# A change to a kernel

A Trainium2 kernel in raw Bass. Each change is traced through the code before it is run; then its result is given, and at the end why.

## The inputs

From the reference program:

~~~python
D_MODEL = 1024
BATCH = 1
SEQ = 1024
DEPTH = 1
HEAD_A = 64
N_HEADS_A = 8
C_A = N_HEADS_A * HEAD_A
R_DECAY = 64
R_ICLR = 64
R_VRES = 32
GN_EPS = HEAD_A * 1e-5
C_B = 512
CONV_W = 3
C_C = 512
POOL_WINDOWS = (2, 4, 8, 16)
N_POOL_GROUPS = 4
G_C = C_C // N_POOL_GROUPS
N_BRANCH = 3
BRANCH_W = 512
NORM_EPS = 1e-6
N_RWKV_IN = 4 * C_A + R_DECAY + R_ICLR
N_CONV_IN = 4 * C_B
N_POOL_IN = 2 * C_C
N_GATE_IN = N_BRANCH * D_MODEL
N_IN = N_RWKV_IN + N_CONV_IN + N_POOL_IN + N_GATE_IN
N_META = 16
CHUNK = 64
META_PAD = (-N_META) % CHUNK
N_FGROUPS = 4
FGROUP_DIM = 128
F_WIDTH = N_FGROUPS * FGROUP_DIM
N_HEADS = 8
HEAD_DK = 128
HEAD_DV = 128
QK_WIDTH = N_HEADS * HEAD_DK
V_WIDTH = N_HEADS * HEAD_DV
QKV_WIDTH = 2 * QK_WIDTH + V_WIDTH
CONV_K = 5
SPLIT_SIZES = (F_WIDTH, QKV_WIDTH, V_WIDTH, 4 * N_HEADS, D_MODEL, D_MODEL)
IN_WIDTH = sum(SPLIT_SIZES)
N_GROUPS = 8
EXPERTS_PER_GROUP = 8
N_EXPERTS = N_GROUPS * EXPERTS_PER_GROUP
TOP_K = 2
D_EXPERT = 256
def setup_inputs(seed=0):
    out = dict(first_inputs(seed))
    for name, value in second_inputs(seed + 1).items():
        if name != "x":
            out[name + "_2"] = value
    return out
def setup_inputs(seed=0):
    import zlib
    import numpy as np
    out = dict(_drawn_inputs(seed))
    spreads = {}
    factors = {'rwkv_w_up': 8.0,
     'rwkv_a0': 3.107,
     'rwkv_gn_b': 4.422,
     'a_log_bwd_2': 2.744,
     'out_norm_g_2': 3.628,
     'b_router_group_2': 17.89,
     'b_router_expert_2': 23.167}
    for name, (base, spread) in spreads.items():
        noise = np.random.default_rng([zlib.crc32(name.encode()), seed]).standard_normal(out[name].shape)
        drawn = base * np.exp(spread * noise) if base else spread * noise
        out[name] = jnp.asarray(drawn.astype(out[name].dtype))
    for name, factor in factors.items():
        out[name] = (out[name] * factor).astype(out[name].dtype)
    return out
~~~

## The kernel

This version passes the check below. Parts that the changes do not touch are left out, as marked.

~~~python
from contextlib import ExitStack, nullcontext
import numpy as np
import concourse.bass as bass
from concourse import mybir
F32 = mybir.dt.float32
I32 = mybir.dt.int32
F32R = mybir.dt.float32r
ALU = mybir.AluOpType
ACT = mybir.ActivationFunctionType
AX = mybir.AxisListType
ds = bass.ds
P = 128
D = 1024
KT = D // P
EPS = 1e-6
SEQ = 1024
N_META = 16
# ... lines 18 to 40 left out
ROWS = 104
NCH = LEN // ROWS
# ... lines 43 to 70 left out
    def __init__(self, eng, sem, base=0):
        self.eng, self.sem, self.base, self.n = eng, sem, base, 0
# ... lines 73 to 77 left out
    def __init__(self, sem, keys):
        self.sem, self.keys, self.n = sem, keys, len(keys)
        self.value = {k: i + 2 for i, k in enumerate(keys)}
        assert len(self.value) == self.n
        self.done = 0
# ... lines 83 to 95 left out
    def __init__(self, program):
        self.program = program
        self.place = next(program)
# ... lines 99 to 102 left out
class Stage:
    def __init__(self, nc, ctx, name):
        self.nc, self.ctx, self.name, self.taken = nc, ctx, name, []
        if ctx:
            ctx.callback(self.give_back)
    def adopt(self, opening):
        self.taken += opening.sems.taken
# ... lines 110 to 112 left out
    def sb(self, name, shape, dt=F32):
        return self.ctx.enter_context(self.nc.sbuf_tensor(f"{self.name}_{name}_sb", shape, dt))
    def ps(self, name, shape, dt=F32):
        return self.ctx.enter_context(self.nc.psum_tensor(f"{self.name}_{name}_ps", shape, dt))
    def sem(self, name):
        self.taken.append(self.nc.alloc_semaphore(name=f"{self.name}_{name}"))
        return self.taken[-1]
    def sems(self, name, n=2):
        return [self.sem(f"{name}{k}") for k in range(n)]
class Projection:
    def __init__(self, nc, ctx, name, kept, n_tok, w, dst):
        st = Stage(nc, ctx, name)
        self.h_hi, self.h_lo = kept
        self.w, self.dst = w.rearrange("(k p) n -> p k n", p=P), dst
        self.pcs = pieces(n_tok)
        self.w_sb = st.sb("w", [P, 2, KT, P])
        self.w_hi = st.sb("w_hi", [P, 2, KT, P], F32R)
        self.w_lo = st.sb("w_lo", [P, 2, KT, P], F32R)
        self.o_sb = st.sb("o", [P, 2, n_tok])
        self.w_ld = st.sems("w_loaded")
        self.w_hi_rdy = st.sem("w_hi_ready")
        self.w_split = st.sem("w_split")
        self.mm_done = st.sem("product_done")
        self.evac = st.sem("evacuated")
        self.stored = st.sems("stored")
        self.next = 0
# ... lines 139 to 150 left out
class Stretch:
    def __init__(self, stream, turns, *ranges):
        self.stream, self.turns = stream, turns
        self.h_hi, self.h_lo, self.w, self.dst, self.pcs = stream.h_hi, stream.h_lo, stream.w, stream.dst, stream.pcs
        self.w_sb, self.w_hi, self.w_lo, self.o_sb = stream.w_sb, stream.w_hi, stream.w_lo, stream.o_sb
        self.w_ld, self.w_hi_rdy, self.w_split = stream.w_ld, stream.w_hi_rdy, stream.w_split
        self.mm_done, self.evac, self.stored = stream.mm_done, stream.evac, stream.stored
        self.tiles = [(column + u * P, n * P) for column, n in ranges for u in range(n)]
        self.per = len(self.tiles)
        assert self.per % 2 == 0 or turns == 1
        self.base = stream.next
        stream.next += turns * self.per
    def bank_in(self, st):
        bank = st.ps("tile_bank", [P, 2, len(self.pcs), 512])
# ... lines 165 to 174 left out
    def load(self, sp, i, u, width=P, column=None):
        s = self.place(u)
        sp.wait_ge(self.w_split, self.number(i, u) + 1)
        at = self.column_of(i, u, width) if column is None else slice(column, column + width)
        sp.dma_start(self.w_sb[:, s, :, 0:width], self.w[:, :, at]).then_inc(self.w_ld[s], 16)
# ... lines 180 to 253 left out
    def wait_tiles_before(self, eng):
        for tile in (self.base - 2, self.base - 1):
            self.stream.wait_stored(eng, tile)
# ... lines 257 to 285 stand in the diff
        block = ctx.enter_context(nc.Block())
        for tiles, _, _ in stretches:
            tiles.psum = lambda s, n: bank[:, 4 * s + n, :]
        extra = beside(st, ident, bank, x_in, xn_rdy, n_tiles) if beside else None
        def each_tile(eng, step, peel=False):
            if extra:
                at = 0
                for tiles, width, after in stretches:
# ... lines 294 to 309 left out
        first, first_width, _ = stretches[0]
        early = range(min(2, len(first.pcs) - 1))
        whole = [-(-(a + m) // rows) for a, m in (first.pcs[n] for n in early)]
# ... lines 313 to 327 stand in the diff
                tiles.load(sp, i, u + 1, column=after)
# ... lines 329 to 331 left out
            if more:
# ... lines 333 to 346 stand in the diff
            for t in range(n_tiles):
# ... lines 348 to 351 left out
                if t + AHEAD < n_tiles:
                    act.wait_ge(ssq_rdy, t + AHEAD - 1)
# ... lines 354 to 363 left out
        def _(dve):
            stream.begin_split(dve)
            def scale(t):
                dve.wait_ge(rstd_rdy, t + 1)
                if t >= AHEAD:
                    dve.wait_ge(tr_done, t - AHEAD + 1)
# ... lines 370 to 376 stand in the diff
                dve.wait_ge(hi_rdy, t + 1)
# ... lines 378 to 381 left out
                if t + AHEAD < n_tiles:
                    scale(t + AHEAD)
# ... lines 384 to 388 left out
            each_tile(dve, split_next)
# ... lines 390 to 396 stand in the diff
                pool.tensor_tensor(rstd[:rows, t:t + 1], ms[:rows, t:t + 1], rms_cols[:rows, 1:2], ALU.pow).then_inc(rstd_rdy, 1)
        @block.tensor
        def _(pe):
            stream.begin_product(pe)
            pe.wait_ge(consts, 32)
            steps = [(n, k) for n in early for k in range(KT)]
            per_tile = -(-len(steps) // (n_tiles - whole[0] - 1))
# ... lines 404 to 426 left out
            def multiply(tiles, i, u, width, after, at):
                begun = len(early) if tiles is first and isinstance(i, int) and i == u == 0 else 0
                tiles.product(pe, i, u, width, between=(lambda n: more.upto((at, n))) if more else None, begun=begun)
            each_tile(pe, multiply, peel=True)
def conv_branch(nc, pT, conv_w, ybT, tiles):
    with ExitStack() as ctx:
        st = Stage(nc, ctx, "conv")
# ... lines 434 to 448 left out
        stored = st.sems("stored")
        block = ctx.enter_context(nc.Block())
        src = pT[CONV_AT:CONV_AT + N_CONV_IN, :].rearrange("(q r) t -> r q t", q=4)
# ... lines 452 to 468 left out
        def _(act):
            def gate(j):
# ... lines 471 to 510 left out
def pool_branch(nc, pT, pool_w, pool_scale, inv_cnt_d, ycT, tiles, opening):
    with ExitStack() as ctx:
        st = Stage(nc, ctx, "pool")
        tiles.bank_in(st)
        G = len(POOL_WINDOWS)
# ... lines 516 to 519 left out
        scale = st.sb("scale", [P, G])
# ... lines 521 to 536 left out
        stored = st.sem("stored")
# ... lines 538 to 569 left out
            def finish(g):
                dve.wait_ge(silu, g + 1)
                dve.wait_ge(mixed, g + 1)
                for h in range(2):
                    last = dve.scalar_tensor_tensor(o[:, g, h * 512:(h + 1) * 512], ps[:, g % 2, h, :], scale[:, g:g + 1],
                                                    sz[:, g, h * 512:(h + 1) * 512], ALU.mult, ALU.mult)
                last.then_inc(out_rdy, 1)
# ... lines 577 to 613 left out
        st = Stage(nc, ctx, "prep")
# ... lines 615 to 620 left out
        raw = st.sb("rkvz", [P, 4, 1 + N])
# ... lines 622 to 645 left out
        cst = st.sem("consts_loaded")
# ... lines 647 to 658 left out
        root = st.sem("root_ready")
# ... lines 660 to 662 left out
        stored = st.sem("stored")
        block = ctx.enter_context(nc.Block())
        src = pT[0:4 * C_BR, :].rearrange("(q r) t -> r q t", q=4)
# ... lines 666 to 803 left out
    def __init__(self, nc, ctx, ar_d, bk_d, v_d):
        st = Stage(nc, ctx, "scan_opening")
        self.ar = st.sb("ar", [P, self.SLOTS, CT, 2, RC])
        self.bk = st.sb("bk", [P, self.SLOTS, CT, 2, RC])
        self.v = st.sb("v", [P, self.SLOTS, CT, RC])
        self.ar_v = ar_d.rearrange("(p c) n w -> c n p w", c=P)
        self.bk_v = bk_d.rearrange("(p c) n w -> c n p w", c=P)
        self.v_v = v_d.rearrange("(p c) (n t) -> c n p t", c=P, t=RC)
        self.ld = st.sems("chunk_loaded", self.SLOTS)
    def load(self, sp, c):
        q = c % self.SLOTS
        for dst, src in ((self.ar, self.ar_v), (self.bk, self.bk_v)):
            sp.dma_start(dst[:, q, :, :, :].rearrange("c p w t -> c p (w t)"),
                         src[:, c:c + 1, :, :].rearrange("c n p w -> c (n p) w")).then_inc(self.ld[q], 16)
        sp.dma_start(self.v[:, q, :, :], self.v_v[:, c:c + 1, :, :].rearrange("c n p t -> c (n p) t")).then_inc(self.ld[q], 16)
# ... lines 819 to 825 left out
        st = Stage(nc, ctx, "scan")
# ... lines 827 to 830 left out
        S = st.sb("S", [P, 2, NP, RC])
# ... lines 832 to 843 left out
        bank = st.ps("bank", [P, 8, 512])
        TILE_B, A_B, B_B, R_B = 0, 2, 4, 6
        tiles.psum = lambda s, n: bank[:, TILE_B + n, :]
        cst = st.sem("consts_loaded")
# ... lines 848 to 851 left out
        stored = st.sems("y_stored")
# ... lines 853 to 855 left out
        order = [("gb",), ("nT",), ("tok",), ("v",), ("gk",), ("NT", 1), ("gv",)]
# ... lines 857 to 885 left out
        here = lambda p, h: h
# ... lines 887 to 1118 left out
                    dr.step(v.tensor_tensor(S[:, 1 - s, :, :], S[:, 1 - s, :, :], wc[:, :, c:c + 1].broadcast_to([P, NP, RC]), ALU.mult), "S")
# ... lines 1120 to 1228 left out
        st = self.sems = Stage(nc, None, "merge")
        self.w = w.rearrange("(k p) d -> p k d", p=P)
        at = MERGE_AT
        def placed(name, shape, dt=F32):
            nonlocal at
            at += 4 * int(np.prod(shape))
            return nc.alloc_sbuf_tensor_at(f"merge_{name}_sb", [P, *shape], dt, offset=at - 4 * int(np.prod(shape)))
# ... lines 1236 to 1245 left out
        self.ya_stored = st.sem("ya_stored")
    def load(self, eng, yT):
        for k in range(CT):
            eng.dma_start(self.y_lo[:, k, :].bitcast(F32), yT[k * P:(k + 1) * P, :]).then_inc(self.y_ld[k], 16)
        for s in range(2):
            eng.dma_start(self.wb[:, s, :, :], self.w[:, :, s * P:(s + 1) * P]).then_inc(self.w_ld[s], 16)
def rwkv_finish(nc, yT_d, bonus_d, sz_d, gn_w, gn_b, blockmean_d, gn_eps_d, yaT, tiles, merge, ybT):
    with ExitStack() as ctx:
        st = Stage(nc, ctx, "fin")
# ... lines 1255 to 1267 left out
        cst = st.sem("consts_loaded")
# ... lines 1269 to 1276 left out
        root = st.sem("root_ready")
# ... lines 1278 to 1281 left out
        rows = lambda j: slice(j * P, (j + 1) * P)
# ... lines 1283 to 1371 left out
        def _(dve):
# ... lines 1373 to 1402 left out
            for j in range(CT):
                if j == 2:
# ... lines 1405 to 1411 stand in the diff
    n_tiles = n_tok // rows
    kts = [w.shape[0] // P for w, _ in branches]
    with ExitStack() as ctx:
        st = Stage(nc, ctx, name)
        if ready_first:
            st.adopt(ready_first)
        KY = sum(kts)
        N0 = 1 if begun is not None else 0
        J0 = kts[0] if ready_first else sum(kts[:N0])
        RAW = 5 if router else 6
        if experts:
# ... lines 1423 to 1430 stand in the diff
        else:
# ... lines 1432 to 1438 stand in the diff
        neghalf = st.sb("neghalf", [P, 1])
        ssq = st.sb("ssq", [P, 2, 2])
        ms = st.sb("ms", [P, 2])
        rstd = st.sb("rstd", [P, 2])
# ... lines 1443 to 1450 left out
        def y_low(j):
            return ready_first.y_lo[:, j, :] if ready_first and j < J0 else y_lo[:, ready(j), :]
# ... lines 1453 to 1456 left out
        def wo_lo(k):
# ... lines 1458 to 1473 stand in the diff
            ident = st.sb("ident", [P, P])
            rms_cols = st.sb("rms_cols", [P, 2])
# ... lines 1476 to 1487 left out
            r_gain, junk = acc[:, 0:D], tmp[:, 0:D]
# ... lines 1489 to 1511 left out
        bank = st.ps("bank", [P, 8, 512])
# ... lines 1513 to 1546 left out
        gain_ld = st.sem("gain_loaded")
        neghalf_ld = st.sem("neghalf_loaded")
        stg_hi_rdy = st.sem("staged_high_ready")
        wo_ld = st.sems("w_out_loaded", KT)
        wb_ld = st.sems("unit_weights_loaded")
        gate_ld = st.sems("unit_gate_loaded")
        sig = st.sem("sigmoid_ready")
        prod = st.sem("product_done")
# ... lines 1555 to 1561 left out
        o_done = st.sem("out_product_done")
        r_ld = st.sems("resid_loaded")
        ssq_rdy = st.sem("ssq_ready")
# ... lines 1565 to 1573 stand in the diff
        number = lambda n, i, s: 2 * i + (n * KT + s)
        pair_loads = lambda n, i: i * 16 + (n * KT // 2 * 16 + 16)
        gate_at = (J0, J0 + 2) if ready_first else (KT - 2, KT + 2)
# ... lines 1577 to 1579 left out
        def units(eng, step, first=True, opened=None, behind_first=None, spare=None):
# ... lines 1581 to 1605 left out
        def _(sp):
# ... lines 1607 to 1611 left out
            def load_unit(unit, behind):
# ... lines 1613 to 1616 left out
                sp.dma_start(gate[:, s, :], gates[n][column(i, s), :]).then_inc(gate_ld[s], 16)
            def load_consts():
                if copy:
                    sp.dma_start(*copy).then_inc(copied, 16)
                if post_gain is not None:
                    sp.dma_start(gain[:, :], post_gain.rearrange("(a d) -> a d", a=1).broadcast_to([P, D])).then_inc(gain_ld, 16)
                sp.dma_start(neghalf[:, :], neghalf_d).then_inc(neghalf_ld, 16)
                if router:
                    for dst, src in router_loads:
                        sp.dma_start(dst, src).then_inc(rt_ld, 16)
            for q in range(2 if N0 else 0):
                sp.sem_inc(wb_ld[q], N0 * KT // 2 * 16)
                sp.sem_inc(gate_ld[q], N0 * KT // 2 * 16)
# ... lines 1630 to 1635 stand in the diff
            if router:
                sp.wait_ge(merged, KT)
# ... lines 1638 to 1641 left out
            def load_res(i, s):
                sp.wait_ge(stored[s], i * 16 + 16)
                sp.dma_start(res[:rows, s, :], resid_in[ds(i * (2 * rows) + s * rows, rows), :]).then_inc(r_ld[s], 16)
            for s in range(2):
                load_res(0, s)
            if experts:
                experts.load_consts(sp)
                sp.wait_ge(prod, n_units + 2)
# ... lines 1650 to 1665 stand in the diff
            pe.sem_inc(prod, N0 * KT + 2)
            def multiply(unit, behind):
                n, i, s = unit
                opening = isinstance(i, int) and (n, i, s) == (N0, 0, 0)
                closing = behind is None
                pe.wait_ge(wb_split, number(*unit) + 3)
                if not opening or ready_first:
# ... lines 1673 to 1715 left out
            turns = n_tiles // 2
# ... lines 1717 to 1744 left out
        def _(act):
# ... lines 1746 to 1796 left out
            def store_out(i, s):
                act.wait_ge(o_rdy, 2 * i + s + 3)
                act.dma_start(resid_out[ds(i * (2 * rows) + s * rows, rows), :], res[:rows, s, :]).then_inc(stored[s], 16)
# ... lines 1800 to 1807 left out
            def norm(i, s, take_before):
                store_out(i, s)
                act.activation(junk[:rows, :], res[:rows, s, :], ACT.Square, scale=D ** -0.5, accum_out=r_ssq[:rows, s:s + 1]).then_inc(sq_rdy, 1)
                take_before()
                act.wait_ge(hn_rdy, 2 * i + s + 1)
# ... lines 1813 to 1828 stand in the diff
                norm(1, 0, lambda: take_hnT(0, 1, first=True))
                norm(1, 1, lambda: take_hnT(1, 0))
                with act.Fori(0, turns - 2) as i:
                    norm(i + 2, 0, lambda: take_hnT(i + 1, 1))
                    norm(i + 2, 1, lambda: take_hnT(i + 2, 0))
# ... lines 1834 to 1841 stand in the diff
                pool.sem_inc(y_split_pool, by_pool(J0))
# ... lines 1843 to 1848 left out
            for k in range(KT):
                if on_pool(k):
                    place_free(pool, k)
                    pool.wait_ge(wo_ld[k], 16)
                    pool.wait_ge(wo_hi_rdy, k + 1)
# ... lines 1854 to 1863 stand in the diff
                    for s in range(2):
                        pool.wait_ge(sq_rdy, 2 * i + s + 1)
                        pool.tensor_tensor(r_ms[:rows, s:s + 1], r_ssq[:rows, s:s + 1], rms_cols[:rows, 0:1], ALU.add).then_inc(r_ms_rdy, 1)
                        pool.wait_ge(r_ms_rdy, 2 * i + s + 1)
                        pool.tensor_tensor(r_rstd[:rows, s:s + 1], r_ms[:rows, s:s + 1], rms_cols[:rows, 1:2], ALU.pow).then_inc(r_rstd_rdy, 1)
        @block.vector
        def _(dve):
            dve.sem_inc(used, N0 * KT + 2)
            dve.sem_inc(o_rdy, 2)
# ... lines 1873 to 1980 left out
            def finish(i, s):
# ... lines 1982 to 2035 left out
            turns = n_tiles // 2
            if not router:
                with dve.Fori(0, turns - 1) as i:
# ... lines 2039 to 2046 stand in the diff
                    stage(1, s)
# ... lines 2048 to 2051 left out
                with dve.Fori(0, turns - 2) as i:
# ... lines 2053 to 2064 left out
def heads_qkv(nc, p2T, taps_d, ones_d, eps_d, qT_d, kT_d, vT_d, tiles, opening):
    with ExitStack() as ctx:
        st = Stage(nc, ctx, "qkv")
# ... lines 2068 to 2085 left out
        bank = st.ps("bank", [P, 2, 512])
        cst = st.sem("consts_loaded")
# ... lines 2088 to 2090 left out
        stored = st.sem("stored")
# ... lines 2092 to 2099 left out
        src = p2T[QKV_AT:Z_AT, :].rearrange("(q r) t -> r q t", q=3)
# ... lines 2101 to 2227 left out
def fourier_and_decays(p2T, tile_stored, chan_d, fold_d, yfT, alog_d, dtb_d, dirs_d, chunk_mask_d, gc_d, tot_d, etot_d, sc_d):
    def beside(st, ident, bank, x_in, x_used, n_x):
        N, H, Q = LEN, LEN // 2, LEN // 4
        G = F_W // P
# ... lines 2232 to 2272 left out
        stored = st.sem("decays_stored")
        n_ld = 16 * 8
        rows = p2T[AB_AT:GF_AT, :].rearrange("(d w h) t -> w d h t", d=2, w=2)
# ... lines 2276 to 2287 left out
        order = (SE, CE, SO, CO)
# ... lines 2289 to 2480 left out
    def __init__(self, nc, ctx, gc_d, etot_d, sc_d, dmask_d, strict_d, ident_d, eye_d, gout_d):
        st = Stage(nc, ctx, "dlt_opening")
        R, N = ROWS, LEN
        self.gc_d, self.etot_d, self.sc_d = gc_d, etot_d, sc_d
        self.ident = st.sb("ident", [P, P])
        self.dmask = st.sb("dmask", [R, 2, R])
        self.strict = st.sb("strict", [R, R])
        self.gout = st.sb("gout", [P, 1])
        self.eye = st.sb("eye_blocks", [P, 64])
        self.gcr = st.sb("gcr", [R, 2, N])
        self.sc = st.sb("sc", [R, 4, 2, 6, NCH])
        self.et = st.sb("etot", [P, 4, 2, NCH])
        self.consts = ((self.dmask[:, :, :], dmask_d), (self.ident[:, :], ident_d), (self.strict[:, :], strict_d),
                       (self.gout[:, :], gout_d), (self.eye[:, :], eye_d))
        self.cst = st.sem("consts_loaded")
        self.gs_ld = st.sem("decays_loaded")
# ... lines 2497 to 2502 left out
    def load(self, sp):
        for dst, src in self.consts:
            sp.dma_start(dst, src).then_inc(self.cst, 16)
        for d in range(2):
            self.load_decays(sp, 0, d)
def delta_scan(nc, p2T, qT_d, kT_d, vT_d, opening, ydT, first_branch, first_gates, merged, next_raw):
# ... lines 2509 to 2512 left out
    rows = (slice(0, CA), slice(CA, R))
    PLACES = 3 * NCH
    with ExitStack() as ctx:
        st = Stage(nc, ctx, "dlt")
        ident, dmask, strict, gout, eye = opening.ident, opening.dmask, opening.strict, opening.gout, opening.eye
        gcr, sc, et = opening.gcr, opening.sc, opening.et
        cst, gs_ld = opening.cst, opening.gs_ld
        neghalf = st.sb("neghalf", [R, NCH])
# ... lines 2521 to 2540 left out
        S = st.sb("S", [P, 2, 2, P])
# ... lines 2542 to 2545 left out
        ssq = st.sb("ssq", [R, NCH])
        ms = st.sb("ms", [R, NCH])
        rstd = st.sb("rstd", [R, NCH])
# ... lines 2549 to 2559 left out
        def placed(name, at, shape, dt=F32):
            return nc.alloc_sbuf_tensor_at(f"dlt_{name}_sb", [P, *shape], dt, offset=at)
# ... lines 2562 to 2567 left out
        gate = placed("unit_gate", w_at + 3 * 4 * 2 * FK * P, [3, N])
# ... lines 2569 to 2586 left out
        bank = st.ps("bank", [P, 8, 512])
# ... lines 2588 to 2594 left out
        stored = st.sem("y_stored")
# ... lines 2596 to 2961 left out
            def finish(h):
                for g in range(NG):
                    yield d_place["y", g]
                    if g:
                        vd.wait(t, h, "y", g - 1)
                    else:
                        gd.wait(t, h, "onorm")
                        if h + 3 < H:
                            aa.wait(t, h + 3, "k", NG - 1)
                        else:
                            aa.wait_turn(t, H)
                            vd.wait_turn(t, h)
                    for j, c in chunks(g):
                        last = t.transpose(bank[:, A_B, j * R:(j + 1) * R], o[:, h % 2, c, :], ident[:R, :R])
                    pd.step(last, "y", g)
# ... lines 2977 to 3041 left out
                    vb.step(v.tensor_tensor(pc[:, us(u), :], pc[:, us(u), :], blocks(P_B[0], k), ALU.add), "P", r, u)
                    px.wait(v, h, "P", r, u)
                    vx.step(v.tensor_copy(pc[:, us(u, 1), :], blocks(P_B[1], k)), "P", r, u)
# ... lines 3045 to 3105 left out
            def finish(h):
                yield sum_place["ms"]
                ad.wait(v, h, "square")
                gd.wait_turn(v, h)
                vd.step(v.tensor_scalar(ms[:, :], ssq[:, :], 1.0 / DK, EPS, ALU.mult, ALU.add), "ms")
                for g in range(NG):
                    yield sum_place["y", g]
                    v.wait_ge(z_ld, 16 * h + 16)
                    pd.wait(v, h, "y", g)
                    a, w = GROUPS[g][0] * R, GROUPS[g][1] * R
                    vd.step(v.scalar_tensor_tensor(zT[:, a:a + w], bank[:, A_B, 0:w], gout[:, 0:1], zT[:, a:a + w], ALU.mult, ALU.mult), "y", g)
# ... lines 3117 to 3209 left out
            def finish(h):
                yield take_place["square"]
                vr.wait_turn(a_, h + 1)
                ar.wait(a_, h, "squares", NCH - 2)
                ad.step(squares(h, NCH - 1), "square")
# ... lines 3215 to 3238 left out
        def _(g_):
# ... lines 3240 to 3297 left out
            def finish(h):
                yield pool_place["rstd"]
                if h == 0:
                    g_.wait_ge(neghalf_rdy, 1)
                vd.wait(g_, h, "ms")
                gd.wait_turn(g_, h)
                gd.step(g_.tensor_tensor(rstd[:, :], ms[:, :], neghalf[:, :], ALU.pow), "rstd")
                gd.wait(g_, h, "rstd")
                gd.step(g_.tensor_tensor(o[:, h % 2, :, :], o[:, h % 2, :, :], rstd[:, :].unsqueeze(2).broadcast_to([R, NCH, P]), ALU.mult), "onorm")
            def merge():
# ... lines 3308 to 3311 left out
                for u in range(KT):
                    yield unit_place[u] - 2
                    g_.wait_ge(fw_high, u + 1)
# ... lines 3315 to 3320 stand in the diff
class ExpertOpening:
    def __init__(self, nc, ctx, cst_d, wg_d, wu_d, wd_d):
        st = Stage(nc, ctx, "ex_opening")
        KY, M = 8, D_EXP // P
        Y, O, GU, DN = KY * LEN, KT * D // 2, 2 * KT * D_EXP, M * D
        self.wg_d, self.wu_d, self.wd_d = wg_d, wu_d, wd_d
        base = nc.sbuf_base
        st.sb("arena", [P, 2 * Y + N_RAW * LEN + KT * LEN])
        def placed(name, at, shape, dt=F32):
            return nc.alloc_sbuf_tensor_at(f"ex_opening_{name}_sb", [P, *shape], dt, offset=base + 4 * at)
# ... lines 3331 to 3341 left out
        self.ident = st.sb("ident", [P, P])
# ... lines 3343 to 3345 left out
        self.before = st.sb("before", [P, P])
        self.ones = st.sb("ones", [P, P])
        self.asg_id = st.sb("asg_id", [ROWS, 2 * NCH])
        self.cst = st.sem("consts_loaded")
        self.w_ld = st.sems("w_loaded", TURN)
        self.d_ld = st.sems("w_down_loaded", TURN)
        self.consts = [(self.ident[:, :], cst_d["ident"]), (self.iota[:, :], cst_d["iota"].broadcast_to([P, P])), (self.part[:, :], cst_d["part"]),
                       (self.wanted[:, :], cst_d["wanted_places"]),
                       (self.before[:, :], cst_d["masks"]), (self.ones[:, :], cst_d["ones"]), (self.asg_id[:, :], cst_d["asg_id"])]
        self.n_cst = 16 * len(self.consts)
    def load_consts(self, sp):
        for dst, src in self.consts:
# ... lines 3358 to 3382 left out
    order = [k for k in range(N_PRE, N_EXP) if len(blocks_of[k]) == 2] + [k for k in range(N_PRE, N_EXP) if len(blocks_of[k]) == 1]
# ... lines 3384 to 3390 left out
def expert_blocks(nc, chosen, low_ids, opening, cst_d, hn_d, weight_d, y_d, resid2, gain_d, out):
    with ExitStack() as ctx:
        st = Stage(nc, ctx, "ex")
# ... lines 3394 to 3397 left out
        PT = TURN // 2
        M = D_EXP // P
        WS = TURN
        XS = PT
        H = D // 2
        assert M == 2 and 2 * BT == P
        ident, iota, part, wanted = opening.ident, opening.iota, opening.part, opening.wanted
        before, ones, asg_id = opening.before, opening.ones, opening.asg_id
# ... lines 3406 to 3438 left out
        bank = st.ps("bank", [P, 8, 512])
# ... lines 3440 to 3445 left out
        OT = SEQ // P
        res, y_back = opening.summed_up, opening.taken_back
        junk = lambda t: wd[t // M][:, t % M, :]
        gain = st.sb("gain", [P, D])
        rms_cols = st.sb("rms_cols", [P, 2])
        o_wt = st.sb("out_weights", [P, OT, 2])
        ssq = st.sb("ssq", [P, OT])
        root = st.sb("root", [P, OT])
        rstd = st.sb("rstd", [P, OT])
# ... lines 3455 to 3497 left out
        x_ld = st.sems("x_gathered", XS)
# ... lines 3499 to 3510 left out
        stored = st.sems("y_stored")
# ... lines 3512 to 3516 left out
        ssq_rdy = st.sem("ssq_ready")
        root_rdy = st.sem("root_ready")
        rstd_rdy = st.sem("rstd_ready")
        o_rdy = st.sem("out_ready")
# ... lines 3521 to 3975 left out
            def finish(t):
                v.wait_ge(rstd_rdy, t + 1)
                v.scalar_tensor_tensor(res[:, t, :], res[:, t, :], rstd[:, t:t + 1], gain[:, :], ALU.mult, ALU.mult).then_inc(o_rdy, 1)
# ... lines 3979 to 3989 left out
def constants():
# ... lines 3991 to 4001 left out
    c = {
# ... lines 4003 to 4010 left out
        "chunk_masks": np.tile(np.stack([m[:RC, :RC] for m in (up_strict, up, low_strict, np.eye(P))], axis=1), (2, 1, 1)),
# ... lines 4012 to 4045 left out
def build(nc, t, c, out):
# ... lines 4047 to 4060 left out
    resid = scratch("resid", [LEN, D])
    with ExitStack() as kept_ctx:
        kept = [kept_ctx.enter_context(nc.sbuf_tensor(f"in1_{n}_sb", [P, KT, SEQ], F32R)) for n in ("h_hi", "h_lo")]
        stream = Projection(nc, kept_ctx, "in1", kept, SEQ, t["w_in"][0], pT)
        def beside(column, end):
# ... lines 4066 to 4076 left out
        merge_opening = MergeOpening(nc, t["w_branch"][0][1])
# ... lines 4078 to 4082 left out
        rwkv_finish(nc, yT_d, bonus_d, sz_d, t["gn_w_cols"], t["gn_b_cols"], c["blockmean"], c["gn_eps"], yaT, some(2), merge_opening, ybT)
        assert at == N_IN
# ... lines 4085 to 4093 stand in the diff
    gc_d = scratch("gc", [HD, LEN])
    tot_d = scratch("tot", [HD, NCH])
    etot_d = scratch("etot", [HD, NCH])
    sc_d = scratch("sc", [HD, ROWS, 6 * NCH])
    resid2 = scratch("resid2", [LEN, D])
    opening_ctx = ExitStack()
    opening = DeltaOpening(nc, opening_ctx, gc_d, etot_d, sc_d, c["dmask"], c["strict"], c["ident"], c["eye_blocks"], t["out_norm_cols"])
    with ExitStack() as kept_ctx:
        kept = [kept_ctx.enter_context(nc.sbuf_tensor(f"in2_{n}_sb", [P, KT, LEN], F32R)) for n in ("h_hi", "h_lo")]
        stream = Projection(nc, kept_ctx, "in2", kept, LEN, t["w_in_2"][0], p2T)
        head_turns = HEADS // 2
# ... lines 4105 to 4111 stand in the diff
    y_raw = nc.alloc_sbuf_tensor_at("y_raw_sb", [P, N_RAW, LEN], F32, offset=MERGED_AT - 4 * N_RAW * LEN)
    with opening_ctx:
# ... lines 4114 to 4141 left out
~~~

## The check

Each version is built for the chip and then run in the instruction-level simulator with its race detector on. The run must end, and the outputs must be finite and agree with the reference within bounds. A version can fail by a data race, a semaphore race, a deadlock, NaN or inf, wrong values, a read of memory that it has not written, or a refusal by the build. The simulator fills memory that was never written with NaN and refuses most reads of bytes that still belong to an earlier tile. The race detector takes semaphore waits and drains, with what follows from them, as order. Queue order serves between TensorE's matmuls and transposes, except in the row-tile case below; on another engine it does not order a compute instruction's write after an earlier compute instruction's read, whatever the distance. It also counts as data races, when nothing orders them, two engines on one PSUM bank and 32-partition quadrant, reads included; two matmuls from different row tiles of one tiling mode into one bank and quadrant; and two Pool instructions in which different Q7 cores both read or both write the same 16 partitions, the cores being counted from each operand's start partition. A wait on an engine's compute instruction covers its earlier compute instructions. Most reads of SBUF or PSUM bytes last written under another tensor's name are refused, padding included.

## Change 1, to the kernel above

~~~diff
--- before.py
+++ after.py
@@ -257,29 +257,90 @@
     def end_store(self, act):
         for s, q in enumerate(self.stored):
             act.wait_ge(q, 16 * ((self.base + self.turns * self.per + 1 - s) // 2) + 16)
-def norm_project(nc, name, src, n_tok, rows, gain, stream, stretches, ident_d, rms_d, beside=None):
+class NormOpening:
+    XS, AHEAD = 4, 3
+    def __init__(self, nc, src, rows, n_tiles, gain, ident_d, rms_d):
+        st = self.sems = Stage(nc, None, "norm_opening")
+        self.src, self.rows = src, rows
+        self.gain_d, self.ident_d, self.rms_d = gain, ident_d, rms_d
+        at = NORM_AT
+        def placed(name, shape):
+            nonlocal at
+            here, at = at, at + -(-4 * int(np.prod(shape)) // 32) * 32
+            return nc.alloc_sbuf_tensor_at(f"norm_opening_{name}_sb", [P, *shape], F32, offset=here)
+        self.x_in = placed("x_in", [self.XS, D])
+        self.gain = placed("gain", [D])
+        self.ident = placed("ident", [P])
+        self.rms_cols = placed("rms_cols", [2])
+        self.ssq, self.ms, self.rstd = (placed(n, [n_tiles]) for n in ("ssq", "ms", "rstd"))
+        self.xn = placed("xn", [self.AHEAD, D])
+        assert at <= NORM_END
+        self.consts = st.sem("consts_loaded")
+        self.gain_ld = st.sem("gain_loaded")
+        self.x_ld = st.sems("x_loaded", self.XS)
+        self.ssq_rdy = st.sem("ssq_ready")
+        self.ms_rdy = st.sem("ms_ready")
+        self.rstd_rdy = st.sem("rstd_ready")
+        self.xn_rdy = st.sem("xn_ready")
+        self.stored = st.sems("source_stored")
+    def load(self, sp):
+        for t in range(self.XS):
+            sp.dma_start(self.x_in[:self.rows, t, :], self.src[t * self.rows:(t + 1) * self.rows, :]).then_inc(self.x_ld[t], 16)
+        sp.dma_start(self.rms_cols[:, :], self.rms_d).then_inc(self.consts, 16)
+        sp.dma_start(self.ident[:, :], self.ident_d).then_inc(self.consts, 16)
+        sp.dma_start(self.gain[:, :], self.gain_d.rearrange("(a d) -> a d", a=1).broadcast_to([P, D])).then_inc(self.gain_ld, 16)
+    def square(self, act, t, junk):
+        act.wait_ge(self.x_ld[t], 16)
+        act.activation(junk, self.x_in[:self.rows, t, :], ACT.Square, scale=D ** -0.5,
+                       accum_out=self.ssq[:self.rows, t:t + 1]).then_inc(self.ssq_rdy, 1)
+    def root(self, pool, t):
+        if t == 0:
+            pool.wait_ge(self.consts, 32)
+        pool.wait_ge(self.ssq_rdy, t + 1)
+        pool.tensor_tensor(self.ms[:self.rows, t:t + 1], self.ssq[:self.rows, t:t + 1], self.rms_cols[:self.rows, 0:1], ALU.add).then_inc(self.ms_rdy, 1)
+        pool.wait_ge(self.ms_rdy, t + 1)
+        pool.tensor_tensor(self.rstd[:self.rows, t:t + 1], self.ms[:self.rows, t:t + 1], self.rms_cols[:self.rows, 1:2], ALU.pow).then_inc(self.rstd_rdy, 1)
+    def scale(self, dve, t):
+        if t == 0:
+            dve.wait_ge(self.gain_ld, 16)
+        dve.wait_ge(self.rstd_rdy, t + 1)
+        dve.scalar_tensor_tensor(self.xn[:self.rows, t, :], self.x_in[:self.rows, t, :], self.rstd[:self.rows, t:t + 1], self.gain[:self.rows, :],
+                                 ALU.mult, ALU.mult).then_inc(self.xn_rdy, 1)
+def norm_project(nc, name, src, n_tok, rows, gain, stream, stretches, ident_d, rms_d, beside=None, opening=None):
     n_tiles = n_tok // rows
     h_hi, h_lo = stream.h_hi, stream.h_lo
     with ExitStack() as ctx:
         st = Stage(nc, ctx, name)
-        ident = st.sb("ident", [P, P])
-        rms_cols = st.sb("rms_cols", [P, 2])
-        gain_sb = st.sb("gain", [P, D])
         XS, AHEAD = 4, 3
-        x_in = st.sb("x_in", [P, XS, D])
-        junk = st.sb("junk", [P, 2, D])
-        ssq = st.sb("ssq", [P, n_tiles])
-        ms = st.sb("ms", [P, n_tiles])
-        rstd = st.sb("rstd", [P, n_tiles])
-        xn = st.sb("xn", [P, AHEAD, D])
+        if not opening:
+            junk = st.sb("junk", [P, 2, D])
+        if opening:
+            st.adopt(opening)
+            assert nc.sbuf_base <= NORM_AT and (opening.XS, opening.AHEAD) == (XS, AHEAD)
+            st.sb("opening", [P, (NORM_END - nc.sbuf_base) // 4])
+            junk = st.sb("junk", [P, 2, D])
+            ident, rms_cols, gain_sb, x_in, xn = opening.ident, opening.rms_cols, opening.gain, opening.x_in, opening.xn
+            ssq, ms, rstd = opening.ssq, opening.ms, opening.rstd
+            consts, gain_ld, x_ld = opening.consts, opening.gain_ld, opening.x_ld
+            ssq_rdy, ms_rdy, rstd_rdy, xn_rdy = opening.ssq_rdy, opening.ms_rdy, opening.rstd_rdy, opening.xn_rdy
+        else:
+            ident = st.sb("ident", [P, P])
+            rms_cols = st.sb("rms_cols", [P, 2])
+            gain_sb = st.sb("gain", [P, D])
+            x_in = st.sb("x_in", [P, XS, D])
+            ssq = st.sb("ssq", [P, n_tiles])
+            ms = st.sb("ms", [P, n_tiles])
+            rstd = st.sb("rstd", [P, n_tiles])
+            xn = st.sb("xn", [P, AHEAD, D])
+            consts = st.sem("consts_loaded")
+            gain_ld = st.sem("gain_loaded")
+            x_ld = st.sems("x_loaded", XS)
+            ssq_rdy = st.sem("ssq_ready")
+            ms_rdy = st.sem("ms_ready")
+            rstd_rdy = st.sem("rstd_ready")
+            xn_rdy = st.sem("xn_ready")
+        normed = AHEAD if opening else 0
         bank = st.ps("bank", [P, 8, 512])
-        consts = st.sem("consts_loaded")
-        gain_ld = st.sem("gain_loaded")
-        x_ld = st.sems("x_loaded", XS)
-        ssq_rdy = st.sem("ssq_ready")
-        ms_rdy = st.sem("ms_ready")
-        rstd_rdy = st.sem("rstd_ready")
-        xn_rdy = st.sem("xn_ready")
         tr_done = st.sem("transposed")
         hT_rdy = st.sem("hT_ready")
         hi_rdy = st.sem("h_high_ready")
@@ -313,15 +374,18 @@
         def load_x(eng, t):
             if t >= XS:
                 eng.wait_ge(xn_rdy, t - XS + 1)
+            if opening and t in (XS, n_tiles - 2):
+                eng.wait_ge(opening.stored[int(t > XS)], opening.all_stored)
             eng.dma_start(x_in[:rows, t % XS, :], src[tokens(t), :]).then_inc(x_ld[t % XS], 16)
         @block.sync
         def _(sp):
-            load_x(sp, 0)
-            sp.dma_start(rms_cols[:, :], rms_d).then_inc(consts, 16)
-            sp.dma_start(ident[:, :], ident_d).then_inc(consts, 16)
-            load_x(sp, 2)
+            if not opening:
+                load_x(sp, 0)
+                sp.dma_start(rms_cols[:, :], rms_d).then_inc(consts, 16)
+                sp.dma_start(ident[:, :], ident_d).then_inc(consts, 16)
+                load_x(sp, 2)
             first.load(sp, 0, 0, first_width)
-            for t in range(3, n_tiles):
+            for t in range(XS if opening else 3, n_tiles):
                 load_x(sp, t)
             more = Beside(extra[0](sp)) if extra else None
             def load_next(tiles, i, u, width, after, at):
@@ -333,14 +397,17 @@
                 more.upto(END)
         @block.scalar
         def _(act):
-            load_x(act, 1)
-            act.dma_start(gain_sb[:, :], gain.rearrange("(a d) -> a d", a=1).broadcast_to([P, D])).then_inc(gain_ld, 16)
+            if opening:
+                act.wait_ge(opening.stored[1], opening.all_stored)
+            else:
+                load_x(act, 1)
+                act.dma_start(gain_sb[:, :], gain.rearrange("(a d) -> a d", a=1).broadcast_to([P, D])).then_inc(gain_ld, 16)
             stream.begin_store(act)
             def square(t):
                 act.wait_ge(x_ld[t % XS], 16 * (t // XS) + 16)
                 act.activation(junk[:rows, t % 2, :], x_in[:rows, t % XS, :], ACT.Square, scale=D ** -0.5,
                                accum_out=ssq[:rows, t:t + 1]).then_inc(ssq_rdy, 1)
-            for t in range(AHEAD):
+            for t in range(normed, AHEAD):
                 if t >= 2:
                     act.wait_ge(ssq_rdy, t - 1)
                 square(t)
@@ -370,7 +437,7 @@
                 dve.scalar_tensor_tensor(xn[:rows, t % AHEAD, :], x_in[:rows, t % XS, :], rstd[:rows, t:t + 1], gain_sb[:rows, :],
                                          ALU.mult, ALU.mult).then_inc(xn_rdy, 1)
             dve.wait_ge(gain_ld, 16)
-            for t in range(AHEAD):
+            for t in range(normed, AHEAD):
                 scale(t)
             first.split(dve, 0, 0, first_width)
             for t in range(n_tiles):
@@ -390,7 +457,7 @@
         @block.gpsimd
         def _(pool):
             pool.wait_ge(consts, 32)
-            for t in range(n_tiles):
+            for t in range(normed, n_tiles):
                 pool.wait_ge(ssq_rdy, t + 1)
                 pool.tensor_tensor(ms[:rows, t:t + 1], ssq[:rows, t:t + 1], rms_cols[:rows, 0:1], ALU.add).then_inc(ms_rdy, 1)
                 pool.wait_ge(ms_rdy, t + 1)
@@ -1405,7 +1472,7 @@
                     low_row_block(3)
                 outputs(j)
 def gate_merge_out(nc, name, n_tok, rows, branches, gates, w_out, post_gain, resid_in, resid_out, neghalf_d, copy=None, router=None,
-                   experts=None, begun=None, ready_first=None):
+                   experts=None, begun=None, ready_first=None, following=None):
     NB = len(branches)
     pcs = pieces(n_tok)
     NPC = len(pcs)
@@ -1423,8 +1490,15 @@
             y_hi, y_lo, raw = experts.y_hi, experts.y_lo, begun[1]
         else:
             y_hi = st.sb("y_hi", [P, KY - J0, n_tok], F32R)
+            res = st.sb("res", [P, 2, D])
             y_lo = st.sb("y_lo", [P, KY - J0, n_tok], F32R)
-            raw = st.sb("raw", [P, RAW, n_tok])
+            def placed(name, at, shape, dt=F32):
+                return nc.alloc_sbuf_tensor_at(f"{name}_sb", [P, *shape], dt, offset=at)
+            raw = placed("mix_raw", NORM_AT, [RAW, n_tok])
+            gate = placed("mix_gate", NORM_AT + 4 * RAW * n_tok, [2, n_tok])
+            stg_hi, stg_lo = (placed(f"mix_{n}", NORM_END + 4 * q * 2 * KT * rows, [2, KT, rows], F32R) for q, n in enumerate(("stg_hi", "stg_lo")))
+            gain = placed("mix_gain", NORM_END + 16 * KT * rows, [D])
+            assert NORM_END + 16 * KT * rows + 4 * D <= MERGE_AT
         if ready_first:
             assert n_tok == D and max(kts) == kts[0]
             wb, wb_hi, wb_lo = ready_first.wb, ready_first.wb_hi, ready_first.wb_lo
@@ -1432,7 +1506,8 @@
             wb = st.sb("wb", [P, 2, max(kts), P])
             wb_hi = st.sb("wb_hi", [P, 2, max(kts), P], F32R)
             wb_lo = st.sb("wb_lo", [P, 2, max(kts), P], F32R)
-        gate = st.sb("gate", [P, 2, n_tok])
+        if experts:
+            gate = st.sb("gate", [P, 2, n_tok])
         tmp = st.sb("tmp", [P, n_tok])
         acc = st.sb("acc", [P, n_tok]) if router else None
         mT = begun[0] if N0 else st.sb("mT", [P, KT, n_tok])
@@ -1458,16 +1533,13 @@
             return wo_first_lo[:, k, :] if k < J0 else in_y(y_lo, k - J0)
         if max(kts) == KT:
             stg_hi, stg_lo = wb_hi[:, :, :, 0:rows], wb_lo[:, :, :, 0:rows]
-        else:
-            stg_hi = st.sb("stg_hi", [P, 2, KT, rows], F32R)
-            stg_lo = st.sb("stg_lo", [P, 2, KT, rows], F32R)
-        res = st.sb("res", [P, 2, D])
+        if experts:
+            res = st.sb("res", [P, 2, D])
         wo_raw = [raw[:, k, 0:D] for k in range(RAW)] + [res[:, s, :] for s in range(2)] + ([acc[:, 0:D]] if router else [])
         assert len(wo_raw) == KT
         wo_place = [min(n for n in range(NB) if sum(kts[:n + 1]) * n_tok >= (k + 1) * D) for k in range(KT)]
         early = [k for k in range(KT) if wo_place[k] < NB - 1]
         assert all(wo_place[k] <= k // 4 for k in early)
-        gain = st.sb("gain", [P, D]) if post_gain is not None else None
         if router:
             assert post_gain is None and max(kts) == KT and n_tok >= D
             r_gain_d, w_rg, b_rg, w_re, b_re, ident_d, rms_d, hn_d, chosen, low_ids, low_ids_d = router
@@ -1565,9 +1637,9 @@
         ms_rdy = st.sem("ms_ready")
         rstd_rdy = st.sem("rstd_ready")
         o_rdy = st.sem("out_ready")
-        stored = st.sems("out_stored")
+        stored = following.stored if following else st.sems("out_stored")
         copied = st.sem("copied")
-        assert not ready_first or nc.sbuf_base <= MERGE_AT
+        assert not ready_first or nc.sbuf_base <= NORM_AT
         block = ctx.enter_context(nc.Block())
         k0 = [sum(kts[:n]) for n in range(NB)]
         n_units = KT * NB
@@ -1630,6 +1702,7 @@
             if ready_first:
                 for q in wb_ld:
                     sp.sem_inc(q, 16)
+                sp.wait_ge(ready_first.ya_stored, 16 * kts[-1])
             else:
                 load_weights(N0, 0, 0)
             units(sp, load_unit, opened=load_consts)
@@ -1650,16 +1723,21 @@
                 for e in range(2):
                     experts.load_gate_up(sp, e, e)
                     experts.load_down(sp, e, e)
-            with sp.Fori(0, n_tiles // 2 - 1) as i:
+            with sp.Fori(0, n_tiles // 2 - 2 if following else n_tiles // 2 - 1) as i:
                 for s in range(2):
                     if router:
                         sp.wait_ge(hn_rdy, 2 * i + s + 1)
                     load_res(i + 1, s)
+            if following:
+                sp.wait_ge(copied, 16)
+                following.load(sp)
+                for s in range(2):
+                    load_res(n_tiles // 2 - 1, s)
             if experts:
                 sp.wait_ge(o_done, n_tiles)
                 for e in range(2, TURN):
                     experts.load_gate_up(sp, e, e)
-            if copy:
+            if copy and not following:
                 sp.wait_ge(copied, 16)
         @block.tensor
         def _(pe):
@@ -1813,16 +1891,24 @@
                 act.dma_start(hn_d[ds(i * (2 * rows) + s * rows, rows), :], hn[:rows, s, :]).then_inc(hn_st[s], 16)
             turns = n_tiles // 2
             if not router:
-                with act.Fori(0, turns) as i:
+                def square_and_store(i, s):
+                    act.wait_ge(o_done, 2 * i + s + 1)
+                    act.wait_ge(o_rdy, 2 * i + s + 1)
+                    for c in range(2):
+                        last = act.activation(bank[:rows, 4 * s + 2 + c, :], bank[:rows, 4 * s + c, :], ACT.Square,
+                                              accum_out=ssq[:rows, s, c:c + 1])
+                    last.then_inc(ssq_rdy, 1)
+                    store_out(i, s)
+                with act.Fori(0, turns - 1) as i:
                     for s in range(2):
-                        if post_gain is not None:
-                            act.wait_ge(o_done, 2 * i + s + 1)
-                            act.wait_ge(o_rdy, 2 * i + s + 1)
-                            for c in range(2):
-                                last = act.activation(bank[:rows, 4 * s + 2 + c, :], bank[:rows, 4 * s + c, :], ACT.Square,
-                                                      accum_out=ssq[:rows, s, c:c + 1])
-                            last.then_inc(ssq_rdy, 1)
-                        store_out(i, s)
+                        square_and_store(i, s)
+                square_and_store(turns - 1, 0)
+                for t in range(following.AHEAD):
+                    if t >= 2:
+                        act.wait_ge(following.ssq_rdy, t - 1)
+                    following.square(act, t, bank[:following.rows, 2 + 4 * (t % 2):4 + 4 * (t % 2), :].rearrange("p b n -> p (b n)"))
+                act.wait_ge(following.ssq_rdy, following.AHEAD)
+                square_and_store(turns - 1, 1)
             else:
                 norm(0, 0, lambda: None)
                 norm(0, 1, lambda: take_hnT(0, 0, first=True))
@@ -1834,8 +1920,11 @@
                 take_hnT(turns - 1, 1)
                 for q in hn_st:
                     act.wait_ge(q, 16 * turns)
-            for q in stored:
-                act.wait_ge(q, 16 * (turns + 1))
+            if following:
+                following.all_stored = 16 * (turns + 1)
+            else:
+                for q in stored:
+                    act.wait_ge(q, 16 * (turns + 1))
         @block.gpsimd
         def _(pool):
             if J0:
@@ -1854,10 +1943,16 @@
                     pool.tensor_tensor(wo_lo(k), wo_raw[k], wo_hi(k).bitcast(F32), ALU.subtract).then_inc(wo_split_pool, 1)
             pool.wait_ge(neghalf_ld, 16)
             if post_gain is not None:
-                with pool.Fori(0, n_tiles // 2) as i:
+                def root(i, s):
+                    pool.wait_ge(ms_rdy, 2 * i + s + 1)
+                    pool.tensor_tensor(rstd[:rows, s:s + 1], ms[:rows, s:s + 1], neghalf[:rows, :], ALU.pow).then_inc(rstd_rdy, 1)
+                with pool.Fori(0, n_tiles // 2 - 1) as i:
                     for s in range(2):
-                        pool.wait_ge(ms_rdy, 2 * i + s + 1)
-                        pool.tensor_tensor(rstd[:rows, s:s + 1], ms[:rows, s:s + 1], neghalf[:rows, :], ALU.pow).then_inc(rstd_rdy, 1)
+                        root(i, s)
+                root(n_tiles // 2 - 1, 0)
+                for t in range(following.AHEAD):
+                    following.root(pool, t)
+                root(n_tiles // 2 - 1, 1)
             if router:
                 pool.wait_ge(rt_ld, n_router)
                 with pool.Fori(0, n_tiles // 2) as i:
@@ -2039,8 +2134,10 @@
                     for s in range(2):
                         finish(i, s)
                         stage(i + 1, s)
-                for s in range(2):
-                    finish(turns - 1, s)
+                finish(turns - 1, 0)
+                for t in range(following.AHEAD):
+                    following.scale(dve, t)
+                finish(turns - 1, 1)
             else:
                 for s in range(2):
                     finish(0, s)
@@ -3315,6 +3412,7 @@
                     g_.tensor_tensor(fw_lo[:, u % 2, :, :], fw_raw[:, u % 2, :, :], fw_hi[:, u % 2, :, :].bitcast(F32), ALU.subtract).then_inc(fw_low, 1)
             windows(prepare, invert, lambda h, beside: None, finish, merge)
 MERGED_AT = 104608
+NORM_AT, NORM_END = 128576, 162112
 SB_END = 229344
 MERGE_AT = SB_END - 4 * (2 * CT * SEQ + 6 * CT * P)
 N_RAW = 5
@@ -4085,9 +4183,10 @@
     gates = [pT[GATE_AT + n * D:GATE_AT + (n + 1) * D, :] for n in range(3)]
     wb = t["w_branch"][0]
     ys = (yaT, ybT, ycT)
+    norm_opening = NormOpening(nc, resid, ROWS, NCH, t["norm1_g_2"][0], c["ident"], c["rms_cols"])
     gate_merge_out(nc, "mix1", SEQ, P, [(wb[n], ys[n]) for n in (1, 2, 0)], [gates[n] for n in (1, 2, 0)],
                    t["w_out"][0], t["post_norm_w"][0], x, resid[N_META:, :], c["neghalf"],
-                   copy=(resid[0:N_META, :], t["meta_tokens_2"]), ready_first=merge_opening)
+                   copy=(resid[0:N_META, :], t["meta_tokens_2"]), ready_first=merge_opening, following=norm_opening)
     p2T = scratch("p2T", [IN2, LEN])
     qT_d, kT_d, vT_d, ydT = (scratch(n, [HEADS * DK, LEN]) for n in ("qT", "kT", "vT", "ydT"))
     yfT = scratch("yfT", [F_W, LEN])
@@ -4105,7 +4204,7 @@
         norm_project(nc, "in2n", resid, LEN, ROWS, t["norm1_g_2"][0], stream,
                      [(stream.stretch(1, (AB_AT, 1)), 4 * HEADS, 0), (stream.stretch(Z_AT // (2 * P), (0, 2)), P, None)], c["ident"], c["rms_cols"],
                      fourier_and_decays(p2T, stream.wait_stored, c["chan"], c["folded"], yfT, t["a_log_cols"], t["dt_bias_cols"], c["dirs"],
-                                        c["chunk_mask2"], gc_d, tot_d, etot_d, sc_d))
+                                        c["chunk_mask2"], gc_d, tot_d, etot_d, sc_d), norm_opening)
         heads_qkv(nc, p2T, t["conv2_taps_cols"], c["ones"], c["rms_cols"], qT_d, kT_d, vT_d,
                   stream.stretch(head_turns, (Z_AT, HEADS // head_turns), (GF_AT, 2 * KT // head_turns)), opening)
     merged = nc.alloc_sbuf_tensor_at("merged_sb", [P, KT, LEN], F32, offset=MERGED_AT)
~~~

### Trace

1. The diff, hunk by hunk.
- `NormOpening`: fixed SBUF tensors from `NORM_AT` (`x_in`, `gain`, `ident`, `rms_cols`, `ssq`, `ms`, `rstd`, `xn`), its own semaphores, and the methods `load`, `square`, `root`, `scale`.
- `norm_project`: adopts these, reserves up to `NORM_END`, sets `normed = 3`; `load_x` waits on `opening.stored`; the first loads and the first three square, root and scale steps go.
- `gate_merge_out` allocation: `raw`, `gate` placed from `NORM_AT`; `stg_hi`, `stg_lo`, `gain` from `NORM_END`; `res` moved.
- `stored` comes from `following`; SP waits on `ya_stored`; the `load_res` loop loses a trip; `following.load` is inserted.
- ACT, Pool, DVE: last turn peeled, three opening steps inserted; junk goes to PSUM banks 2-3 and 6-7; the final `stored` waits on ACT are dropped.
- Constants and `build` calls.

2. Space. The opening takes 16384 + 4096 + 512 + 32 + 3×64 + 12288 = 33504 bytes with `NCH` = 10 (1040/104), ending at 162080, under 162112. For mix1, `raw` is 6×4096 = 24576 and `gate` 8192, ending at 161344. `NORM_END + 16*8*128 + 4096` = 182592. `MERGE_AT` = 229344 − 4×(8192 + 3072) = 184288 with `CT` = 4. Both asserts hold. The totals behind `nc.sbuf_base <= NORM_AT` cannot be formed.

3. Overlap map, as offsets from `NORM_AT`. `x_in` 0..16384 covers `raw` slots 0-3. Opening `gain` 16384..20480 is slot 4. `ident`, `rms_cols`, `ssq`, `ms`, `rstd` at 20480..21216 lie in slot 5. `xn` 21216..33504 covers the rest of slot 5 and both `gate` slots. Are the reads of `wo_raw[k] = raw[:, k, 0:D]` finished before `following.load` overwrites them?

4. SP's loop now runs `Fori(0, 2)`: `load_res(1, s)` waits `stored[s] >= 32`, `load_res(2, s)` waits `stored[s] >= 48`. With 16 as the opening count, 48 is the store of tile (1, s). `store_out(1, 1)` waits `o_rdy >= 6`, which is DVE's `finish(1, 1)`, behind ACT's `o_done >= 4` and ms chain. Those output products contract over all of `wo_hi` and `wo_lo`, whose splits are the last readers of `raw`. The product's own waits are left out, but a finished product has consumed the splits. The `gate` readers precede DVE's `finish`, and a wait on it covers DVE's earlier work. The overwrite is ordered.

5. Does `following.load` read `resid` rows that are stored? It reads tiles 0..3, rows 0..415. `copied >= 16` covers rows 0..15. Mix tiles 0..3 write `resid_out` rows 0..511, which are `resid` rows 16..527, and both `stored[s] >= 48` waits cover them. 415 < 527 closes it.

6. Later tiles in `norm_project`. `all_stored` = 16×5 = 80. At t = 4, `stored[0] >= 80` gives mix tiles 0, 2, 4, 6. Tile 6's store followed `o_rdy >= 9`; its residual came from `load_res(3, 0)`, which waited `stored[0] >= 64` only. Norm tiles 4..7 read `resid` rows 416..831, which are mix rows 400..815, mix tiles 3..6. Tile 5 is (2, 1), whose store brings `stored[1]` to 64. SP itself executed `load_res(3, 1)` with `sp.wait_ge(stored[1], 64)` in the earlier block, and SP issues these loads. Norm tile 8 reads rows 832..935, mix rows 816..919, reaching mix tile 7 at 896; `t == n_tiles - 2` = 8 waits `stored[1] >= 80`. Covered. ACT's dropped waits are replaced by these two and by ACT's own `stored[1]` wait.

7. Semaphore counts across stages. After the opening, `ssq_rdy`, `ms_rdy`, `rstd_rdy`, `xn_rdy` are 3, `x_ld[t]` 16, `consts` 32, `gain_ld` 16. `load_x(4)` waits `xn_rdy >= 1` before overwriting slot 0; `square(3)` waits `x_ld[3] >= 16`; `square(4)` waits `x_ld[0] >= 32`. Pool resumes at t = 3 with `ssq_rdy >= 4`. The numbering continues unbroken.

8. Cycle check of the peeled turn. ACT: `square_and_store(3, 0)` needs `o_rdy >= 9` from `finish(3, 0)`, which needs `root(3, 0)` and `load_res(3, 0)`. None needs the opening squares. DVE's `scale(t)` needs Pool's `root(t)`, which needs ACT's `square(t)`, issued after `store_out(3, 0)`. `stage(3, 1)` is issued inside DVE's loop, so `o_done >= 8` does not depend on them. No cycle forms.

9. PSUM junk, t = 0 and t = 2: banks 2-3. The previous writer is the Square of (3, 0) on ACT; `act.wait_ge(o_rdy, 9)` inside `store_out(3, 0)` follows `finish(3, 0)`, which consumed `ssq`. For t = 2, `following.ssq_rdy >= 1` orders it after t = 0. The operand is fp32, 1024 elements over two adjacent banks, within ScalarE's PSUM free size.

10. PSUM junk, t = 1: `2 + 4` to `4 + 4`, banks 6-7. The previous ACT writer is the Square of (2, 1), followed by `store_out(2, 1)` waiting `o_rdy >= 8`. The next writer (3, 1) is behind `following.ssq_rdy >= 3`. Can another engine be on banks 6-7 then? PE's product of (3, 1) may be running, since `o_done >= 8` is not yet waited for. The Square reads its result from `bank[4*s + c]`, banks 4-5, and treats 6-7 as junk, so the printed lines place PE's output in 4-5. PE's lines are left out. With `post_gain` and no router no transposes appear in the output phase.

11. The fixed placements against the preceding stage. `raw`, `gate`, `stg_*`, `gain` now sit at 128576..182592, where `rwkv_finish` may have held tensors, and its `yaT` stores may outlive its block, as `ya_stored` suggests. The added `sp.wait_ge(ready_first.ya_stored, 16 * kts[-1])` = 64, four stores for `CT` = 4, precedes `load_unit`'s gate loads and `load_consts`. The lines that load `raw` are left out, so the issuing engine is not visible. `res` was moved between `y_hi` and `y_lo`, away from its earlier address.

12. Names before first read. `x_in`, `gain`, `ident`, `rms_cols` are written by `load`; `ssq`, `ms`, `rstd`, `xn` columns 0..2 by the opening steps on 104 rows, and read on 104 rows. `st.sb("opening", ...)` is only a reservation. The `h_hi`, `h_lo` and stream buffers of in2 lie below `NORM_AT` by the assert and may overlap mix1's `res`, which stores (3, 0) and (3, 1) may still read. `first.load(sp, ...)` writes `w_sb` before any `stored` wait. `h_hi` is 33280 bytes, twice is 66560, then `w_sb`; `res` sits after `y_hi` (8×4096 = 32768), 8192 bytes long, hence inside the `h_hi`/`h_lo` range or the opening before it, not `w_sb`. `h` is written downstream of ACT, which first waits `stored[1] >= 80`; store (3, 0) was issued earlier from the same queue but counts on `stored[0]`. The writers of `h` are left out.

13. For the router call, `gain` is no longer set to `None`; its printed use is under `post_gain is not None`, and `stg_hi` comes from `wb_hi` by `max(kts) == KT`.

14. Weighing. No printed line shows a fault. The riskiest accesses are the in2 writes over `res` while store (3, 0) or (3, 1) is in flight, closed on the printed side by `act.wait_ge(opening.stored[1], opening.all_stored)`, and the junk write to banks 6-7, kept apart from the product banks 4-5. If the version fails, a data race in those places is likeliest. The forecast is a pass.

Verdict before the run: it passes the check (chance of passing: 62 in 100).

### Result

The version passed the check. It also gave the right result on a Trainium2 chip.

## Why change 1 passed

A near version failed with a data race:

~~~text
RaceCondition: Single-core race (core 0)
WRITE(mix_gate_sb_9833) without proper synchronization with prior op READ(fin_silu_z_sb) that updates merge_ya_stored to 48, but this WRITE only waited on merge_ya_stored >= 32 since its last clear or decrement (12 increments before that are not counted). Both are SDMA packets (numbered per (queue, engine) ring, over the whole run, in the order their producers registered them): prior is packets on HWDGE queue of Activation (qActDynamicHW) engines 0,1,2,3,4,5,6,7,8,9,10,11,12,13,14,15 (#95 on engine 0); current is packets on HWDGE queue of SP (qSPDynamicHW) engines 0,1,2,3,4,5,6,7,8,9,10,11,12, [cut]
[cut]
~~~

From that version to this one:

~~~diff
--- before.py
+++ after.py
@@ -1703,4 +1703,5 @@
                 for q in wb_ld:
                     sp.sem_inc(q, 16)
+                sp.wait_ge(ready_first.ya_stored, 16 * kts[-1])
             else:
                 load_weights(N0, 0, 0)
@@ -1904,5 +1905,8 @@
                 square_and_store(turns - 1, 0)
                 for t in range(following.AHEAD):
-                    following.square(act, t, bank[:following.rows, 2:4, :].rearrange("p b n -> p (b n)"))
+                    if t >= 2:
+                        act.wait_ge(following.ssq_rdy, t - 1)
+                    following.square(act, t, bank[:following.rows, 2 + 4 * (t % 2):4 + 4 * (t % 2), :].rearrange("p b n -> p (b n)"))
+                act.wait_ge(following.ssq_rdy, following.AHEAD)
                 square_and_store(turns - 1, 1)
             else:
~~~

The weakest place was the new fixed placement of `raw` and `gate` from `NORM_AT`. `gate` covers bytes 153152 to 161344, and the preceding `rwkv_finish` stage held SBUF tensors in that range. The near version's message names the pair. SP's DMA into `mix_gate_sb`, the gate load in `load_unit`, overwrote `fin_silu_z_sb` while a DMA on the Activation queue could still be reading it. That DMA raises `merge_ya_stored` to 48, and, as the message puts it, the write had only waited for 32.

In the kernel before the change, `gate` came from `st.sb("gate", ...)` at a bump-allocated address, likely clear of that tensor; the allocation totals are left out.

The rule comes from the Trainium skill, "DMA: Bandwidth & Descriptors": placing two DMAs on the same queue or engine is not a substitute for a wait, and the engine issuing the later one should wait for the full completion count of the earlier one.

The added line `sp.wait_ge(ready_first.ya_stored, 16 * kts[-1])` asks for 64, with `kts[-1]` = 512/128 = 4. It stands before `units(sp, load_unit, opened=load_consts)`, so the gate loads and the `gain` load follow all four `yaT` stores, the one that reaches 48 included. The `yaT` store lines are left out, so the count of four stores rests on `CT` = 4 and the message's 16-step values. The other hunk spreads the `Square` junk over banks 2-3 and 6-7 and adds ACT waits on `following.ssq_rdy`; it touches neither the gate load nor `ya_stored`, and the printed part of the message names none of its accesses. This version also gave the right result on a chip.

The trace in hindsight. Step 11 decided it: it named the `rwkv_finish` overlap and the `ya_stored` wait of 64 before the gate loads, the pair in the message. Step 14 ranked other places as riskiest, the `h` writes over `res` and the junk in banks 6-7, and left out step 11's. Steps 4, 10, 11 and 12 rested on left-out lines: PE's waits and banks, the `raw` loads, the writers of `h`. Step 4 also assumed an opening count of 16 on `stored`. The run settles these doubts, and step 2's unformed `nc.sbuf_base <= NORM_AT` totals, as far as the checker goes.

To carry over. When a change pins an SBUF tensor to a fixed offset that an earlier stage used, list the earlier stage's store DMAs that may still read those bytes. Check that the engine issuing the first load there waits for their full completion count.
